# A change to a kernel

A Trainium2 kernel in Tile. Each change is traced through the code before it is run; then its result is given, and at the end why.

## The inputs

From the reference program:

~~~python
D_MODEL = 1024
BATCH = 1
SEQ = 128
DEPTH = 1
DEC_BATCH = 1
DEC_SEQ = 512
PAST_LEN = 128
GRID_W = 64
FFT_GROUPS = 4
FFT_GC = 128
FFT_W = FFT_GROUPS * FFT_GC
SGU_GROUPS = 4
SGU_GC = 128
SGU_W = SGU_GROUPS * SGU_GC
SGU_CHUNK = 128
GLA_H = 4
GLA_DK = 128
GLA_DV = 256
GLA_LR = 16
GLA_GATE_NORM = 16.0
GLA_CHUNK = 64
D_FF = 2816
N_BRANCH = 3
N_ADA = 6
LN_EPS = 1e-5
SPLITS = [FFT_W, SGU_W, SGU_W, GLA_H * GLA_DK, GLA_H * GLA_DK, GLA_H * GLA_DV, GLA_H * GLA_DV, 2 * GLA_LR, N_BRANCH * D_MODEL]
D_IN = sum(SPLITS)
kernel_name = "hybrid_fourier_sgu_gla_diffusion_step"
_first_inputs = setup_inputs
_narrow_inputs = setup_inputs
~~~

The reference program's inputs, by name, type and shape:

~~~text
x_prompt: float32 [1, 128, 1024]
x_sample: float32 [1, 512, 1024]
state_gla: float32 [1, 1, 2, 4, 128, 256]
c: float32 [1, 1024]
c_ctx: float32 [1024]
w_in: float32 [1, 1024, 7712]
b_merge: float32 [1, 3, 1024]
w_fft_out: float32 [1, 512, 1024]
sgu_g: float32 [1, 512]
sgu_ws: float32 [1, 4, 128, 128]
sgu_b: float32 [1, 4, 128]
w_sgu_out: float32 [1, 512, 1024]
gla_w2: float32 [1, 2, 16, 512]
gla_b: float32 [1, 2, 512]
gla_norm_g: float32 [1, 256]
w_gla_out: float32 [1, 1024, 1024]
w_o: float32 [1, 1024, 1024]
ln1_g: float32 [1, 1024]
ln1_b: float32 [1, 1024]
w_ada: float32 [1, 1024, 6144]
b_ada: float32 [1, 6144]
w_up: float32 [1, 1024, 5632]
w_dw: float32 [1, 3, 3, 2816]
b_dw: float32 [1, 2816]
w_down: float32 [1, 2816, 1024]
ln2_g: float32 [1, 1024]
ln2_b: float32 [1, 1024]
~~~

## The kernel

This version passes the check below. Parts that the changes do not touch are left out, as marked.

~~~python
import math
from contextlib import ExitStack
import numpy as np
import concourse.bass as bass
import concourse.tile as tile
from concourse import mybir
from concourse._compat import with_exitstack
F32 = mybir.dt.float32
F32R = mybir.dt.float32r
I32 = mybir.dt.int32
U32 = mybir.dt.uint32
AF = mybir.ActivationFunctionType
ALU = mybir.AluOpType
PSUM = bass.MemoryType.PSUM
P = 128
D = 1024
KT = D // P
TP = 128
TS = 512
T = TP + TS
NT = T // P
H = 4
DK = 128
DV = 256
LR = 16
CH = 64
DFF = 2816
NF = DFF // P
PARTS = [range(0, 6), range(6, 14), range(14, 22)]
N_CHUNKS = 152
VL = DV + 2 * LR
LAG = 12
AHEAD = 2
HOOK = 2, 7
FFT_FILL = 8, 2
MANUAL3 = {mybir.EngineType.PE, mybir.EngineType.DVE, mybir.EngineType.Activation}
GRID_W = 64
GRID_H = TS // GRID_W
NFQ = 258
EPS = 1e-5
ALPHA = 2.0 ** 0.25
MAGIC = float(0x5F3759DF - 0x400000 - 0x40000000)
HALVES = ((0, 320), (320, 320))
TILES = ((0, 384), (384, 256))
C_A, C_U, C_SV, C_Q, C_K, C_V, C_R, C_LR, C_GM = 0, 512, 1024, 1536, 2048, 2560, 3584, 4608, 4640
PB_ADA, PB_MERGE, PB_GLAB, PB_GNORM, PB_SGUG, PB_BDW, PB_WDW = 0, 32, 56, 64, 66, 70, 92
N_PAR = PB_WDW + 9 * NF
CI_ID, CI_MF, CI_MB, CI_SB, CI_S2 = 0, 128, 256, 384, 640
N_CST = CI_S2 + 2
# ... lines 50 to 83 left out
        for nh in range(2):
# ... lines 85 to 88 left out
def pack_params(w):
    def cols(v):
        v = v.reshape(-1)
        return v.reshape(v.size // P, P).T
    ba = w["b_ada"].reshape(6, D)
    gb = w["gla_b"].reshape(2, H, DK)
    return np.concatenate(
        [cols(ba[1]), cols(ba[0]), cols(ba[4]), cols(ba[3]), cols(w["b_merge"]), cols(gb),
         cols(w["gla_norm_g"]), cols(w["sgu_g"]), cols(w["b_dw"]), cols(w["w_dw"])],
        axis=1,
    )
# ... lines 100 to 103 left out
    same = (m // CH) == (l // CH)
# ... lines 105 to 123 left out
def layer_kernel(ctx, tc, wst, wada, par, cst, ftab, ttab, cond, x, state, sgub, wst_t, rows, bg, y, snew):
    nc = tc.nc
    V, A, PE = nc.vector, nc.scalar, nc.tensor
    plan = {}
    names = {"n": 0}
    def nm(s):
        names["n"] += 1
        return f"{s}_{names['n']}"
    cp = ctx.enter_context(tc.tile_pool(name="cp", bufs=1))
    strm = ctx.enter_context(tc.tile_pool(name="strm", bufs=2))
    hp = ctx.enter_context(tc.tile_pool(name="hp", bufs=16))
    gop = ctx.enter_context(tc.tile_pool(name="gop", bufs=16))
    mp = ctx.enter_context(tc.tile_pool(name="mp", bufs=8))
    pps = ctx.enter_context(tc.tile_pool(name="pps", bufs=2, space=PSUM))
    p1s = ctx.enter_context(tc.tile_pool(name="p1s", bufs=4, space=PSUM))
    def ppt(s="pp"):
        return pps.tile([P, 2, 512], F32, tag="pp", name=nm(s))
    def p1t(s="p1"):
        return p1s.tile([P, 512], F32, tag="p1", name=nm(s))
    def ht():
        return hp.tile([P, T], F32R, tag="h", name=nm("h"))
    def got(dt=F32R):
        return gop.tile([P, T], dt, tag="go", name=nm("go"))
    def mt():
        return mp.tile([P, T], F32, tag="m", name=nm("m"))
    def pv(pp):
        return pp[:, :, 0:320]
    def tv(t):
        return t.rearrange("p (a b) -> p a b", a=2)
    def low(out, src, hi):
        V.tensor_tensor(out, src, hi.bitcast(F32), op=ALU.subtract)
    def raw_chunk(src):
        r = strm.tile([P, 1024], F32, tag="raw", name=nm("raw"))
        nc.sync.dma_start(out=r, in_=src)
        return r
    def ada_chunk(pool, i):
        r = pool.tile([P, 4 * NFQ], F32, tag="rawa", bufs=2, name=nm("rawa"))
        nc.sync.dma_start(out=r[:, 0:1024], in_=wada[i])
        return r
    def raw_weights(*spec):
        i = plan.setdefault(spec, len(plan))
        return raw_chunk(wst[i])
    def chunk(*spec):
        return split(raw_weights(*spec))
    def split(r):
        wh = strm.tile([P, 1024], F32R, tag="wh", bufs=4, name=nm("wh"))
        wl = strm.tile([P, 1024], F32R, tag="wl", bufs=4, name=nm("wl"))
        A.copy(wh, r)
        low(wl, r, wh)
        return wh, wl
    def mm3(out, l, r, start, stop):
        PE.matmul(out, lhsT=l[0], rhs=r[0], start=start, stop=False)
        PE.matmul(out, lhsT=l[0], rhs=r[1], start=False, stop=False)
        PE.matmul(out, lhsT=l[1], rhs=r[0], start=False, stop=stop)
    def sl(pair, s):
        return pair[0][:, s], pair[1][:, s]
    def proj_cm(pp, w, acts, off=0):
        for _ in proj_steps(pp, w, acts, off):
            pass
    def proj_steps(pp, w, acts, off=0):
        n = len(acts)
        for o, (g0, gn) in zip((pp[:, 0], pp[:, 1]), HALVES):
            for k in range(n):
                mm3(o[:, 0:gn], sl(w, slice(off + k * P, off + (k + 1) * P)),
                    sl(acts[k], slice(g0, g0 + gn)), k == 0, k == n - 1)
                yield
    def proj_step(banks, w, acts, k):
        for o, (g0, gn) in zip(banks, HALVES):
            mm3(o[:, 0:gn], sl(w, slice(k * P, (k + 1) * P)), sl(acts[k], slice(g0, g0 + gn)),
                k == 0, k == KT - 1)
    def newton_steps(pool, var, n, pre, scale=1.0):
        hv = pool.tile([P, n], F32, tag=pre + "hv", name=nm(pre + "hv"))
        yy = pool.tile([P, n], F32, tag=pre + "y", name=nm(pre + "y"))
        tt = pool.tile([P, n], F32, tag=pre + "t", name=nm(pre + "t"))
# ... lines 198 to 213 left out
    def newton(pool, var, n, pre, scale=1.0):
        yy, steps = newton_steps(pool, var, n, pre, scale)
        for _ in steps:
            pass
        return yy
    def weave(*streams):
        streams = [iter(s_) for s_ in streams]
        while streams:
            for s_ in list(streams):
                try:
                    f = next(s_)
                except StopIteration:
                    streams.remove(s_)
                    continue
                if f is not None:
                    f()
    def stats(pool, src, pre):
        n = src.shape[1] // 512
        st = pool.tile([P, n, 6], F32, tag=pre + "st", name=nm(pre + "st"))
        mv = pool.tile([P, 2], F32, tag=pre + "mv", name=nm(pre + "mv"))
        for i in range(n):
            V.bn_stats(st[:, i, :], src[:, i * 512:(i + 1) * 512])
        V.bn_aggr(mv, st.rearrange("p a b -> p (a b)"))
        return mv[:, 0:1], newton(pool, mv[:, 1:2], 1, pre)
    def bc(ap, n):
        return ap.to_broadcast(list(ap.shape[:-1]) + [n])
    cs_t = cp.tile([P, N_CST], F32, name="cst")
    par_t = cp.tile([P, N_PAR], F32, name="par")
# ... lines 242 to 245 left out
    selb = cp.tile([P, 256], F32R, name="selb")
    half = cp.tile([P, 26], F32, name="half")
    mod = cp.tile([P, 2, KT, 4], F32, name="mod")
    csil = cp.tile([P, KT, 32], F32, name="csil")
    Tz = [cp.tile([P, P], F32, name=f"tz{i}") for i in range(2)]
    Uz = [cp.tile([P, P], F32, name=f"uz{i}") for i in range(2)]
    def pcol(base, i):
        return par_t[:, base + i:base + i + 1]
    def ada_cm(pool, which, j, raws, pa=None):
# ... lines 255 to 262 left out
        part = pool.tile([P, 256], F32, tag="adap", bufs=2, name=nm("adap"))
        A.copy(part, pa[:, 0:256])
        def spread():
            pb = pa[:, 256:260]
            for i in range(2):
                PE.matmul(pb[:, 2 * i:2 * i + 2], lhsT=part[:, i * P:(i + 1) * P], rhs=sel2,
                          start=True, stop=True)
            V.tensor_scalar(mod[:, which, j, 0:2], pb[:, 0:2], pcol(PB_ADA, 16 * which + j), 1.0,
                            op0=ALU.add, op1=ALU.add)
            V.tensor_scalar(mod[:, which, j, 2:4], pb[:, 2:4], pcol(PB_ADA, 16 * which + 8 + j), None,
                            op0=ALU.add)
        return spread
    def ada_row(pool, out, which, n0):
        pas, parts = {}, {}
        def step(g, nh, load):
            if g == 0:
                pas[nh] = p1t("adar")
            pa = pas[nh]
            for i, r in enumerate(load(n0 + nh * 4 + g)):
                PE.matmul(pa[32 * g:32 * g + 32, :], lhsT=csil[:, 2 * g + i, :], rhs=r,
                          start=(i == 0), stop=(i == 1))
        def take(nh):
            parts[nh] = pool.tile([P, 512], F32, tag="adar", bufs=2, name=nm("adar"))
            if nh:
                V.tensor_copy(parts[nh], pas[nh])
            else:
                A.copy(parts[nh], pas[nh])
        def finish(nh):
            part = parts[nh]
            brow = pool.tile([2, 512], F32, tag="brow", bufs=1, name=nm("brow"))
            nc.sync.dma_start(out=brow, in_=bg[which, nh * 512:(nh + 1) * 512].partition_broadcast(2))
            hi = pool.tile([P, 512], F32R, tag="adah", bufs=1, name=nm("adah"))
            lo = pool.tile([P, 512], F32R, tag="adal", bufs=1, name=nm("adal"))
            V.tensor_tensor(part[0:2, :], part[0:2, :], brow, op=ALU.add)
            A.copy(hi, part)
            low(lo, part, hi)
            for cd in range(2):
                pb = p1t("adab")
                PE.matmul(pb, lhsT=selb[:, cd * P:(cd + 1) * P], rhs=hi, start=True, stop=False)
                PE.matmul(pb, lhsT=selb[:, cd * P:(cd + 1) * P], rhs=lo, start=False, stop=True)
                A.copy(out[:, cd, nh * 512:(nh + 1) * 512], pb)
        return step, take, finish
    def ada_halves(r):
        return [r[:, i * 512:(i + 1) * 512] for i in range(2)]
    def ada_pair(i):
        pair = [mt()[:, 0:512] for _ in range(2)]
        for e, r in enumerate(pair):
            nc.sync.dma_start(out=r, in_=wada[i, :, e * 512:(e + 1) * 512])
        return pair
    def norm_stats(pool, a, sums, junk, pre):
        nmu = pool.tile([P, 1], F32, tag=pre + "nmu", name=nm(pre + "nmu"))
        ssq = pool.tile([P, 1], F32, tag=pre + "ssq", name=nm(pre + "ssq"))
        if len(sums) == 2:
            V.tensor_scalar(nmu, sums[0], sums[1], -1.0 / D, op0=ALU.add, op1=ALU.mult)
        else:
            V.tensor_scalar(nmu, sums[0], -1.0 / D, None, op0=ALU.mult)
        A.activation(junk, a, AF.Square, bias=nmu, accum_out=ssq)
        return nmu, newton(pool, ssq, 1, pre, 1.0 / D)
    def modulate(hi, tmp, src, which, k, cd, eng):
        sc = mod[:, which, k, cd:cd + 1]
        sh = mod[:, which, k, 2 + cd:3 + cd]
        A.activation(hi, src, AF.Identity, bias=sh, scale=sc)
        if eng is A:
            A.activation(tmp, src, AF.Identity, bias=sh, scale=sc)
        else:
            V.tensor_scalar(tmp, src, sc, sh, op0=ALU.mult, op1=ALU.add)
    A.preload_act_table_set("natural_log_exp_and_others")
    first = {}
    with tc.tile_pool(name="p0", bufs=1, reuse_waits="tile") as p0:
        xa = p0.tile([P, NT, D], F32, name="xa")
        cc = p0.tile([P, KT, 2], F32, name="cc")
        ce = p0.tile([P, KT, 2], F32, name="ce")
        zero = p0.tile([P, P], mybir.dt.bfloat16, name="zero")
        raws = {}
        def load_ada(k):
            for i in range(2):
                r = p0.tile([P, 1024], F32, tag="wa", bufs=6, name=nm("wa"))
                nc.sync.dma_start(out=r, in_=wada[2 * k + i])
                raws[k, i] = r
        def load_first(name, spec):
            r = raw_weights(*spec)
            wh = strm.tile([P, 1024], F32R, tag="wh", bufs=4, name=nm("wh"))
            wl = strm.tile([P, 1024], F32R, tag="wl", bufs=4, name=nm("wl"))
            first[name] = wh, wl
            fill[name] = r
# ... lines 348 to 370 left out
        def col(tag, n=1):
            return p0.tile([P, n], F32, name=nm(tag))
        def fill_h(name):
            A.copy(first[name][0], fill[name])
        def fill_l(name):
            low(first[name][1], fill[name], first[name][0])
        def turn_x(t):
            pp = ppt("xT")
            flat = pp.rearrange("p a b -> p (a b)")
            for k in range(KT):
                PE.transpose(flat[:, k * P:(k + 1) * P], xa[:, t, k * P:(k + 1) * P], ident)
            return flat
        def turn_halves(t):
            out = [p1t("xT"), p1t("xT")]
            for k in range(KT):
                PE.transpose(out[k // 4][:, (k % 4) * P:(k % 4 + 1) * P], xa[:, t, k * P:(k + 1) * P], ident)
            return out
        def warm(o, n):
            for _ in range(n):
                PE.matmul(o[:, 0:P], lhsT=zero, rhs=zero, start=True, stop=True)
        def make_h(k):
            tmp = p0.tile([P, T], F32, tag="htmp", bufs=2, name=nm("htmp"))
            hi, lo = ht(), ht()
            c = slice(k * P, (k + 1) * P)
            modulate(hi[:, 0:TP], tmp[:, 0:TP], xa[:, 0, c], 0, k, 0, V)
            v4 = lambda a: a[:, TP:].rearrange("p (t n) -> p t n", n=P)
            modulate(v4(hi), v4(tmp), xa[:, 1:NT, c], 0, k, 1, V)
            low(lo, tmp, hi)
            h.append((hi, lo))
        def bn(t):
            st = p0.tile([P, 2, 6], F32, name=nm("st"))
            mv = col("mv", 2)
            ops = [lambda i=i: V.bn_stats(st[:, i, :], xa[:, t, i * 512:(i + 1) * 512]) for i in range(2)]
            return mv, ops + [lambda: V.bn_aggr(mv, st.rearrange("p a b -> p (a b)"))]
        def sums(t):
            s_ = col("sum")
            junk = p0.tile([P, D], mybir.dt.bfloat16, tag="junk", bufs=1, name=nm("junk"))
            A.activation(junk, xa[:, t, :], AF.Identity, accum_out=s_)
            return s_, col("nmu"), col("var")
        def squares(t, s_, nmu, var):
            V.tensor_scalar(nmu, s_, -1.0 / (32 * D), None, op0=ALU.mult)
            junk = p0.tile([P, D], mybir.dt.bfloat16, tag="junk", bufs=1, name=nm("junk"))
            A.activation(junk, xa[:, t, :], AF.Square, bias=nmu, scale=1.0 / 32, accum_out=var)
        def apply_v(t, mu, rs):
            V.tensor_scalar(xa[:, t, :], xa[:, t, :], mu, rs, op0=ALU.subtract, op1=ALU.mult)
        def apply_a(t, nmu, rs):
            V.tensor_scalar(nmu, nmu, 32.0, rs, op0=ALU.mult, op1=ALU.mult)
            A.activation(xa[:, t, :], xa[:, t, :], AF.Identity, bias=nmu, scale=rs)
        ada = lambda k: ada_cm(p0, 0, k, [raws[k, i] for i in range(2)])
        with tc.manual_schedule(engines=MANUAL3):
# ... lines 421 to 429 left out
            mv0, ops = bn(0)
            weave(ops)
            r0, st = newton_steps(p0, mv0[:, 1:2], 1, "s0")
            weave(st, [lambda: V.tensor_scalar(ce, ce, 1.0, None, op0=ALU.add), lambda: V.reciprocal(ce, ce),
                       lambda: V.tensor_tensor(csil[:, :, 0:2], cc, ce, op=ALU.mult), None, None, None,
                       lambda: squares(1, *s1)])
# ... lines 436 to 438 left out
            mv2, ops = bn(2)
            weave(ops)
            r1, st1 = newton_steps(p0, s1[2], 1, "s1")
            r2, st2 = newton_steps(p0, mv2[:, 1:2], 1, "s2")
            mv4, ops = bn(4)
            weave(st1, st2, [None, lambda: squares(3, *s3)] + ops)
            apply_a(1, s1[1], r1)
            A.copy(xa[:, 0, :], t0)
            warm(wm, 72)
            r3, st3 = newton_steps(p0, s3[2], 1, "s3")
            r4, st4 = newton_steps(p0, mv4[:, 1:2], 1, "s4")
            weave([lambda: apply_v(2, mv2[:, 0:1], r2)], st3, st4)
            t2 = turn_halves(2)
            t1 = turn_x(1)
# ... lines 453 to 472 left out
            def v_step(k):
                w, c = first[f"vl{k // 3}"], k % 3 * VL
                for t in range(NT):
                    mm3(vb[t][:, 0:VL], sl(h[k], slice(t * P, (t + 1) * P)), sl(w, slice(c, c + VL)),
                        k == 0, k == KT - 1)
            def q_step(k):
                proj_step((qb[:, 0], qb[:, 1]), first["q"], h, k)
            def refill(name):
                fill_h(name)
                fill_l(name)
# ... lines 483 to 516 left out
    def more(n):
        while n and fill:
            try:
                next(fill[0])
                n -= 1
            except StopIteration:
                fill.pop(0)
    def run(g):
        for _ in g:
            pass
    def gate_steps(branch, j, pool=None):
        w = chunk("cm", "w_in", C_GM + branch * D + j * P)
        pp = ppt("gm")
        yield from proj_steps(pp, w, h)
        g = pool.tile([P, T], F32, tag="gate", bufs=3, name=nm("gate")) if pool else mt()
        A.activation(tv(g), pv(pp), AF.Tanh, bias=half[:, branch * 8 + j:branch * 8 + j + 1], scale=0.5)
        opened[branch, j] = g
    def gate(pool, branch, j):
        if (branch, j) not in opened:
            run(gate_steps(branch, j, pool))
        return opened.pop((branch, j))
    oT = []
    with tc.tile_pool(name="pg", bufs=1, reuse_waits="tile") as pg:
        def tmp_t():
            return pg.tile([P, T], F32, tag="tmp", bufs=3, name=nm("tmp"))
        def c10(t):
            return t.rearrange("p (c l) -> p c l", l=CH)
        def c5(t):
            return t.rearrange("p (s c l) -> p s c l", c=2, l=CH)
# ... lines 546 to 576 left out
        def gates(hd, dirs=range(2)):
            for d in dirs:
                run(gate_chain(hd, d))
        def scaled(hd, which, banks):
            s_, store = ((DK ** -0.5, qs), (1.0, ks))[which]
            dst = pg.tile([P, T], F32, tag="qk"[which], bufs=2, name=nm("qk"))
            store[hd] = dst
            if isinstance(banks, tuple):
                for o, (g0, gn) in zip(banks, HALVES):
                    A.mul(dst[:, g0:g0 + gn], o[:, 0:gn], s_)
            else:
                A.mul(tv(dst), pv(banks), s_)
        def proj_qk(hd, which, w=None):
            if w is None:
                w = chunk("cm", "w_in", (C_Q, C_K)[which] + hd * DK)
            pp = ppt("qkp")
            yield from proj_steps(pp, w, h)
            scaled(hd, which, pp)
        def keep_v(t, o, copy):
            vt = pg.tile([P, DV], F32, tag=f"v{t}", bufs=2, name=nm("v"))
            copy(vt, o)
            return vt
# ... lines 599 to 613 left out
        def proj_r(hd, i):
            w = early.pop(("r", hd, i), None) or chunk("cm", "w_in", C_R + hd * DV + i * P)
            pp = ppt("rp")
            yield from proj_steps(pp, w, h)
            sr = pg.tile([P, T], F32, tag="silr", bufs=2, name=nm("silr"))
            A.activation(tv(sr), pv(pp), AF.Tanh, scale=0.5)
            V.scalar_tensor_tensor(tv(sr), tv(sr), 1.0, pv(pp), op0=ALU.add, op1=ALU.mult)
            sils[hd, i] = sr
        def prepare_steps(hd):
            q, k = qs.pop(hd), ks.pop(hd)
            qx = pg.tile([P, NT, 6, CH], F32, tag="qx", name=nm("qx"))
# ... lines 625 to 627 left out
            for d in range(2):
                last = c10(g_[d])[:, :, CH - 1:CH] if d == 0 else c10(g_[d])[:, :, 0:1]
                dl.append(tmp_t())
                de.append(pg.tile([P, 2 * NT, 1], F32, tag="dec", bufs=4, name=nm("dec")))
# ... lines 632 to 644 left out
            for d in range(2):
                d2 = pg.tile([P, NT, 1], F32, tag="dec2", bufs=4, name=nm("dec2"))
# ... lines 647 to 661 left out
        def prepare(hd):
            run(prepare_steps(hd))
        os2 = {}
        def attend(hd, hooks=()):
# ... lines 666 to 668 left out
            S = [{}, {}]
            for d in range(2):
                s0 = pg.tile([P, DV], F32, tag=f"S{d}{1 if d == 0 else 4}", name=nm("S"))
# ... lines 672 to 674 left out
            def turn(s):
                p1 = p1t("kdTp")
                for d in range(2):
                    PE.transpose(p1[:, d * P:(d + 1) * P], kds[d][:, s * P:(s + 1) * P], ident)
                kdT[s] = pg.tile([P, 256], F32, tag="kdT", bufs=4, name=nm("kdT"))
                A.copy(kdT[s], p1[:, 0:256])
            def advance(d, s):
                p1 = p1t("dS")
                PE.matmul(p1[:, 0:DV], lhsT=kdT[s][:, d * P:(d + 1) * P], rhs=v[s], start=True, stop=True)
                if s == 0:
                    so = pg.tile([P, DV], F32, tag="jk", bufs=1, name=nm("so"))
                    A.copy(so, p1[:, 0:DV])
                    nc.sync.dma_start(out=snew[d, hd], in_=so)
                else:
                    n = s + 1 if d == 0 else s - 1
                    sn = pg.tile([P, DV], F32, tag=f"S{d}{n}", name=nm("S"))
                    V.scalar_tensor_tensor(sn, S[d][s], dec2[d][:, s], p1[:, 0:DV], op0=ALU.mult, op1=ALU.add)
                    S[d][n] = sn
            ats = {}
            def scores(s):
# ... lines 695 to 704 left out
                at = pg.tile([P, P], F32, tag="at", bufs=2, name=nm("at"))
                V.tensor_tensor(at, tz, uz, op=ALU.add)
                ats[s] = at
            ms = pg.tile([P, NT], F32, tag="ms", bufs=2, name=nm("ms"))
            os_ = {}
            def output(s):
                po = p1t("op")
                PE.matmul(po[:, 0:DV], lhsT=ats[s], rhs=v[s], start=True, stop=(s == 0))
                if s:
                    PE.matmul(po[:, 0:DV], lhsT=qx[:, s, 0:2, :], rhs=S[0][s], start=False, stop=False)
                    PE.matmul(po[:, 0:DV], lhsT=qx[:, s, 4:6, :], rhs=S[1][s], start=False, stop=True)
                ot = pg.tile([P, DV], F32, tag=f"o{s}", name=nm("o"))
                V.tensor_copy(ot, po[:, 0:DV])
                jk = pg.tile([P, DV], F32, tag="jk", bufs=1, name=nm("jk"))
                A.activation(jk, po[:, 0:DV], AF.Square, scale=1.0 / 16, accum_out=ms[:, s:s + 1])
                os_[s] = ot
            def go(*ops):
                for f, *a_ in ops:
                    f(*a_)
                more(1)
                hooks["n"] = hooks.get("n", 0) + 1
                if hooks["n"] in hooks:
                    gates(*hooks[hooks["n"]])
                    more(1)
# ... lines 729 to 834 left out
    def merge(g, pp, j):
        if len(m) <= j:
            m.append(g)
            V.scalar_tensor_tensor(tv(g), tv(g), 1.0, pv(pp), op0=ALU.add, op1=ALU.mult)
        else:
            V.scalar_tensor_tensor(tv(g), tv(g), 1.0, pv(pp), op0=ALU.add, op1=ALU.mult)
            V.tensor_tensor(m[j], m[j], g, op=ALU.add)
    with tc.tile_pool(name="pf", bufs=1, reuse_waits="tile") as pf:
# ... lines 843 to 848 left out
        ft = pf.tile([P, 512], F32, name="ftab")
        nc.sync.dma_start(out=ft, in_=ftab)
        csh = pf.tile([P, 256], F32R, name="csh")
        csl = pf.tile([P, 256], F32R, name="csl")
# ... lines 853 to 855 left out
        for i in range(2):
            r = pf.tile([P, 4 * NFQ], F32, tag="rawa", bufs=2, name=nm("ttr"))
            nc.sync.dma_start(out=r, in_=ttab[i])
            a = pf.tile([P, 4 * NFQ], F32R, name=f"tth{i}")
            b = pf.tile([P, 4 * NFQ], F32R, name=f"ttl{i}")
# ... lines 861 to 866 left out
        def mix_in(g):
            w = chunk("cm", "w_in", C_A + g * P)
            pp = ppt("fa")
            yield from proj_steps(pp, w, h)
            ah = pf.tile([P, T], F32R, tag="ah", bufs=1, name=nm("ah"))
            al = pf.tile([P, T], F32R, tag="al", bufs=1, name=nm("al"))
            A.copy(tv(ah), pv(pp))
            low(tv(al), pv(pp), tv(ah))
            mixed[g] = ah, al
        def channel_dft(g):
            pq = {}
            for t in (1, 2, 3, 4, 0):
# ... lines 879 to 882 left out
                if t == 0:
                    pr = pf.tile([P, 256], F32, tag="pq0", bufs=1, name=nm("pq0"))
                    A.copy(pr, p1[:, 0:256])
                    pq[t] = pr
                else:
                    ph = pf.tile([P, 256], F32R, tag=f"pqh{t}", bufs=1, name=nm("pqh"))
                    pl = pf.tile([P, 256], F32R, tag=f"pql{t}", bufs=1, name=nm("pql"))
# ... lines 890 to 893 left out
        def token_dft(pq):
            aft = pf.tile([P, T], F32, tag="aft", bufs=1, name=nm("aft"))
# ... lines 896 to 907 left out
            us = pf.tile([P, NFQ], F32, tag="us", bufs=1, name=nm("us"))
# ... lines 909 to 927 left out
        w2_ = None
        for j in range(KT):
            ada_cm(pf, 1, j, [ada_chunk(pf, 16 + 2 * j + i) for i in range(2)])()
            g = gate(pf, 0, j)
            if j % 2 == 0:
                w2_ = chunk("cm2", "w_fft_out", j * P)
            pp = ppt()
            proj_cm(pp, w2_, af, off=(j % 2) * 512)
            merge(g, pp, j)
    wo = {}
    def wide(*spec):
        r = raw_weights(*spec)
        out = []
        for nh in range(2):
            c = r[:, nh * 512:(nh + 1) * 512]
            hi, lo = got()[:, 0:512], got()[:, 0:512]
            A.copy(hi, c)
            low(lo, c, hi)
            out.append((hi, lo))
        return out
    def halves(w):
        return [sl(w, slice(i * 512, (i + 1) * 512)) for i in range(2)]
    def wo_wide(kk):
        wo[kk] = wide("tm", "w_o", 0, 1024, kk)
    def wo_chunk(kk):
        wo[kk] = halves(chunk("tm", "w_o", 0, 1024, kk))
    late = ctx.enter_context(tc.tile_pool(name="late", bufs=1, reuse_waits="tile"))
    g1 = late.tile([P, 2, D], F32, tag="g12", name="g1")
    ada_step, ada_take, ada_finish = ada_row(late, g1, 0, 32)
    with tc.tile_pool(name="psg", bufs=1, reuse_waits="tile") as pq_:
        wsT = pq_.tile([P, 4, P], F32, name="wsT")
        nc.sync.dma_start(out=wsT, in_=wst_t)
        sb_bc = pq_.tile([P, 4, P], F32, name="sbbc")
        nc.sync.dma_start(out=sb_bc, in_=sgub.partition_broadcast(P))
        wv = [chunk("tm", "w_in", C_SV, 512, 2 * g) for g in range(4)]
        vn = []
        for t in range(NT):
            p1 = p1t()
            for kk in range(KT):
                c0 = (kk % 2) * 512
                mm3(p1, sl(h[kk], slice(t * P, (t + 1) * P)), sl(wv[kk // 2], slice(c0, c0 + 512)),
                    kk == 0, kk == KT - 1)
            vt = pq_.tile([P, 512], F32, tag=f"sv{t}", name=nm("sv"))
            A.activation(vt, p1, AF.Gelu_apprx_tanh)
            mu, rs = stats(pq_, vt, "sg")
            V.tensor_scalar(vt, vt, mu, rs, op0=ALU.subtract, op1=ALU.mult)
            vn.append(vt)
        pr = []
        for g in range(4):
            w = chunk("cm", "w_in", C_U + g * P)
            pp = ppt()
            proj_cm(pp, w, h)
            u = pq_.tile([P, T], F32, tag="u", bufs=2, name=nm("u"))
            A.activation(tv(u), pv(pp), AF.Gelu_apprx_tanh)
            pm = ppt()
            flat = pm.rearrange("p a b -> p (a b)")
            for t in range(NT):
                PE.matmul(flat[:, t * P:(t + 1) * P], lhsT=vn[t][:, g * P:(g + 1) * P], rhs=wsT[:, g, :],
                          start=True, stop=True)
            vm = pq_.tile([P, T], F32, tag="vm", bufs=2, name=nm("vm"))
            sb = sb_bc[:, g:g + 1, :].to_broadcast([P, NT, P])
            V.scalar_tensor_tensor(vm.rearrange("p (n q) -> p n q", q=P),
                                   flat[:, 0:T].rearrange("p (n q) -> p n q", q=P),
                                   pcol(PB_SGUG, g), sb, op0=ALU.mult, op1=ALU.add)
            V.tensor_tensor(u, u, vm, op=ALU.mult)
            hi, lo = got(), got()
            A.copy(hi, u)
            low(lo, u, hi)
            pr.append((hi, lo))
        for j in range(KT):
            ada_step(j % 4, j // 4, lambda i: ada_halves(ada_chunk(pq_, i)))
            if j % 4 == 3:
                ada_take(j // 4)
                ada_finish(j // 4)
            g = gate(pq_, 1, j)
            if j % 2 == 0:
                w2_ = chunk("cm2", "w_sgu_out", j * P)
            pp = ppt()
            proj_cm(pp, w2_, pr, off=(j % 2) * 512)
            merge(g, pp, j)
            if j >= 5 and j < 7:
                wo_wide(j - 5)
    mm_ = []
    for j in range(KT):
        hi, lo = ht(), ht()
        A.mul(hi, m[j], 0.5)
        V.scalar_tensor_tensor(lo, m[j], 0.5, hi.bitcast(F32), op0=ALU.mult, op1=ALU.subtract)
        mm_.append((hi, lo))
    accp = ctx.enter_context(tc.tile_pool(name="acc", bufs=1, reuse_waits="tile"))
    acc = [accp.tile([P, D], F32, name=f"acc{t}") for t in range(NT)]
    h2 = []
    xn = {}
    up = {}
    landed = {}
    with tc.tile_pool(name="pl", bufs=1, reuse_waits="tile") as pl:
        lng = pl.tile([P, D], F32, name="lng")
        lnb = pl.tile([P, D], F32, name="lnb")
        nc.sync.dma_start(out=lng, in_=rows[0].partition_broadcast(P))
        nc.sync.dma_start(out=lnb, in_=rows[1].partition_broadcast(P))
        pso = {}
        def mix(t, order, part=range(KT)):
            if part[0] == 0:
                pp = ppt("wo")
                pso[t] = [pp[:, 0], pp[:, 1]]
            for n in part:
                kk = order[n]
                for nh in range(2):
                    mm3(pso[t][nh], sl(mm_[kk], slice(t * P, (t + 1) * P)), wo[kk][nh], n == 0, n == KT - 1)
        sums = {}
        def evac(t, part=range(2)):
            cd = 0 if t == 0 else 1
            if part[0] == 0:
                xt = pl.tile([P, D], F32, tag="xr", bufs=2, name=nm("xr"))
                nc.sync.dma_start(out=xt, in_=x[t * P:(t + 1) * P, :])
                sums[t] = pl.tile([P, 3], F32, tag="sums", bufs=3, name=nm("sums")), xt
            sm_, xt = sums[t]
            a = acc[t]
            for nh in part:
                c = slice(nh * 512, (nh + 1) * 512)
                V.tensor_tensor(a[:, c], pso[t][nh], g1[:, cd, c], op=ALU.mult)
                V.scalar_tensor_tensor(a[:, c], xt[:, c], ALPHA, a[:, c], op0=ALU.mult, op1=ALU.add,
                                       accum_out=sm_[:, nh:nh + 1])
        def norm(t):
            a = acc[t]
            sm_, xt = sums[t]
            nm2 = pl.tile([P, 1], F32, tag="nm2", bufs=2, name=nm("nm2"))
            for pre in ("s1", "s2"):
                nmu = pl.tile([P, 1], F32, tag=pre + "nmu", bufs=2, name=nm(pre + "nmu"))
                ssq = pl.tile([P, 1], F32, tag=pre + "ssq", bufs=2, name=nm(pre + "ssq"))
                if pre == "s1":
                    V.tensor_scalar(nmu, sm_[:, 0:1], sm_[:, 1:2], -1.0 / D, op0=ALU.add, op1=ALU.mult)
                else:
                    V.tensor_scalar(nmu, sm_[:, 2:3], -1.0 / D, None, op0=ALU.mult)
                yield
                A.activation(xt, a, AF.Square, bias=nmu, accum_out=ssq)
                if pre == "s1":
                    V.scalar_tensor_tensor(a, a, nmu, lng, op0=ALU.add, op1=ALU.mult)
                yield
                rs, steps = newton_steps(pl, ssq, 1, pre + str(t % 2), 1.0 / D)
                yield from steps
                if pre == "s1":
                    V.scalar_tensor_tensor(a, a, rs, lnb, op0=ALU.mult, op1=ALU.add, accum_out=sm_[:, 2:3])
                    yield
            V.tensor_tensor(nm2, nmu, rs, op=ALU.mult)
            yield
            xn[t] = [mt(), mt()] if t < 3 else [xt[:, 0:512], xt[:, 512:]]
            for nh in range(2):
                if nh == 0 or t < 3:
                    A.activation(xn[t][nh][:, 0:512], a[:, nh * 512:(nh + 1) * 512], AF.Identity, bias=nm2, scale=rs)
                else:
                    V.tensor_scalar(xn[t][nh][:, 0:512], a[:, nh * 512:(nh + 1) * 512], nmu, rs,
                                    op0=ALU.add, op1=ALU.mult)
        def turn_xn(t0, t1, ks):
            n = (t1 - t0) * P
            p1 = p1t("xT2")
            for i, k in enumerate(ks):
                for t in range(t0, t1):
                    PE.transpose(p1[:, i * n + (t - t0) * P:i * n + (t - t0 + 1) * P],
                                 xn[t][k // 4][:, (k % 4) * P:(k % 4 + 1) * P], ident)
            return {k: p1[:, i * n:(i + 1) * n] for i, k in enumerate(ks)}
        def channel(t0, t1, k, src, eng):
            n = (t1 - t0) * P
            c = slice(t0 * P, t1 * P)
            if k == len(h2):
                h2.append((got(), got()))
            tmp = pl.tile([P, 256], F32, tag="htmp", bufs=4, name=nm("htmp"))
            hi, lo = h2[k]
            modulate(hi[:, c], tmp[:, 0:n], src[k], 1, k, 0 if t0 == 0 else 1, eng)
            low(lo[:, c], tmp[:, 0:n], hi[:, c])
        def open_up(j, i):
            if j == 2:
                r = raw_weights("cm", "w_up", i * DFF + j * P)
                w = []
                for e in range(2):
                    hi, lo = ht(), ht()
                    A.copy(hi[:, 0:512], r[:, e * 512:(e + 1) * 512])
                    low(lo[:, 0:512], r[:, e * 512:(e + 1) * 512], hi[:, 0:512])
                    w += [sl((hi, lo), slice(n * P, (n + 1) * P)) for n in range(4)]
                up[j, i] = w, []
                return
            w = chunk("cm", "w_up", i * DFF + j * P)
            if j == 0:
                pp = ppt("up")
                up[j, i] = w, [pp[:, 0], pp[:, 1]]
            else:
                up[j, i] = w, [p1t("up")]
        def land(j, i, gi):
            if (j, i) not in landed:
                landed[j, i] = mt()
            g0, gn = TILES[gi]
            A.copy(landed[j, i][:, g0:g0 + gn], up[j, i][1][gi][:, 0:gn])
        def first_up(gi, i, ks=range(KT), js=range(2)):
            g0, gn = TILES[gi]
            for k in ks:
                for j in js:
                    w, o = up[j, i]
                    if gi == len(o):
                        o.append(p1t("up"))
                    mm3(o[gi][:, 0:gn], w[k] if j == 2 else sl(w, slice(k * P, (k + 1) * P)),
                        sl(h2[k], slice(g0, g0 + gn)), k == 0, k == KT - 1)
        for kk in range(4, KT):
            wo_chunk(kk)
        for kk in range(2, 4):
            wo_wide(kk)
        for t in range(NT - 1):
            mix(t, [0, 1, 4, 5, 6, 7, 2, 3])
            if t < 3:
                evac(t)
                weave(norm(t))
        order = [4, 5, 6, 7, 0, 1, 2, 3]
        t0 = lambda k, e: channel(0, 1, k, x0, e)
        t1 = lambda k, e: channel(1, 3, k, x1, e)
        def tick(n):
            for _ in range(n):
                for g in list(back):
                    if next(g, back) is back:
                        back.remove(g)
        with tc.manual_schedule(engines=MANUAL3):
            mix(4, order, range(0, 6))
            evac(3)
            for j in range(2):
                open_up(j, 0)
            x0 = turn_xn(0, 1, range(4))
            x1 = turn_xn(1, 3, (0, 1))
            x1.update(turn_xn(1, 3, (2, 3)))
            mix(4, order, range(6, KT))
            for k in range(4):
                t0(k, A)
                t1(k, V)
            first_up(0, 0, range(0, 1))
            x0 = turn_xn(0, 1, range(4, KT))
            first_up(0, 0, range(1, 2))
            x1 = turn_xn(1, 3, (4, 5))
            first_up(0, 0, range(2, 3))
            x1.update(turn_xn(1, 3, (6, 7)))
            evac(4, (0,))
            for k in (4, 5):
                t0(k, A)
                t1(k, V)
            open_up(0, 1)
            for k in (6, 7):
                t0(k, A)
                t1(k, V)
            first_up(0, 0, range(3, KT))
            evac(4, (1,))
            open_up(1, 1)
            land(1, 0, 0)
            g2 = late.tile([P, 2, D], F32, tag="g12", name="g2")
            ada_step, ada_take, ada_finish = ada_row(late, g2, 1, 40)
            first_up(0, 1)
            back = [norm(3), norm(4)]
            tick(2)
            open_up(2, 0)
            for g in range(4):
                ada_step(g, 0, ada_pair)
            first_up(0, 0, range(KT), (2,))
            tick(9)
            open_up(2, 1)
            land(1, 1, 0)
            ada_take(0)
            first_up(0, 1, range(KT), (2,))
            tick(3)
            land(2, 0, 0)
            tick(99)
            def last_channels(k):
                x3 = turn_xn(3, 5, (k, k + 1))
                for e in range(2):
                    channel(3, 5, k + e, x3, V if e else A)
            for k in range(0, KT, 2):
                last_channels(k)
                if k == 2:
                    land(2, 1, 0)
            for g in range(4):
                ada_step(g, 1, ada_pair)
            first_up(1, 0, range(KT), (0,))
            first_up(1, 1, range(KT), (0,))
            ada_take(1)
            for j in (1, 2):
                for i in range(2):
                    first_up(1, i, range(KT), (j,))
        for j in range(3):
            for i in range(2):
                land(j, i, 1)
                if j == 0:
                    land(j, i, 0)
        for nh in range(2):
            ada_finish(nh)
    with tc.tile_pool(name="pu", bufs=1, reuse_waits="tile") as pu:
        lng = pu.tile([P, D], F32, name="lng2")
        lnb = pu.tile([P, D], F32, name="lnb2")
        nc.sync.dma_start(out=lng, in_=rows[2].partition_broadcast(P))
        nc.sync.dma_start(out=lnb, in_=rows[3].partition_broadcast(P))
        def expand(j):
            at = []
            for i in range(2):
                if (j, i) in landed:
                    a = landed.pop((j, i))
                else:
                    a = mt()
                    w = chunk("cm", "w_up", i * DFF + j * P)
                    pp = ppt("up")
                    proj_cm(pp, w, h2)
                    A.copy(tv(a), pv(pp))
                at.append(a)
            a, gt = at
            cv = mt()
            def tap(r, c):
                return pcol(PB_WDW, (r * 3 + c) * NF + j)
            V.tensor_scalar(cv, a, tap(1, 1), pcol(PB_BDW, j), op0=ALU.mult, op1=ALU.add)
            for c, (o0, o1, i0) in ((0, (1, TP, 0)), (2, (0, TP - 1, 1))):
                V.scalar_tensor_tensor(cv[:, o0:o1], a[:, i0:i0 + o1 - o0], tap(1, c), cv[:, o0:o1],
                                       op0=ALU.mult, op1=ALU.add)
            ag = a[:, TP:].rearrange("p (r c) -> p r c", c=GRID_W)
            cg = cv[:, TP:].rearrange("p (r c) -> p r c", c=GRID_W)
            for r in range(3):
                for c in range(3):
                    if r == 1 and c == 1:
                        continue
                    r0, r1 = max(0, 1 - r), GRID_H - max(0, r - 1)
                    c0, c1 = max(0, 1 - c), GRID_W - max(0, c - 1)
                    V.scalar_tensor_tensor(cg[:, r0:r1, c0:c1],
                                           ag[:, r0 + r - 1:r1 + r - 1, c0 + c - 1:c1 + c - 1],
                                           tap(r, c), cg[:, r0:r1, c0:c1], op0=ALU.mult, op1=ALU.add)
            A.activation(cv, cv, AF.Gelu_apprx_tanh)
            V.tensor_tensor(cv, cv, gt, op=ALU.mult)
            hi, lo = ht(), ht()
            A.copy(hi, cv)
            low(lo, cv, hi)
            return hi, lo
        def contract(pr, ws, t, c0, cn, first, accum=None):
            cd = 0 if t == 0 else 1
            p1 = p1t("dn")
            n = len(pr)
            o = c0 % 512
            for i in range(n):
                mm3(p1[:, 0:cn], sl(pr[i], slice(t * P, (t + 1) * P)), sl(ws[i // 2][i % 2], slice(o, o + cn)),
                    i == 0, i == n - 1)
            c = slice(c0, c0 + cn)
            ftmp = pu.tile([P, 512], F32, tag="ftmp", bufs=2, name=nm("ftmp"))
            V.tensor_tensor(ftmp[:, 0:cn], p1[:, 0:cn], g2[:, cd, c], op=ALU.mult)
            if accum is None:
                V.scalar_tensor_tensor(acc[t][:, c], acc[t][:, c], ALPHA if first else 1.0, ftmp[:, 0:cn],
                                       op0=ALU.mult, op1=ALU.add)
            else:
                V.scalar_tensor_tensor(acc[t][:, c], ftmp[:, 0:cn], 1.0, acc[t][:, c], op0=ALU.mult, op1=ALU.add,
                                       accum_out=accum)
        for part in PARTS[:-1]:
            pr = []
            for j in part:
                pr.append(expand(j))
            for nh in range(2):
                ws = [halves(chunk("tm", "w_down", nh * 512, 512, j)) for j in part[::2]]
                for t in range(NT):
                    contract(pr, ws, t, nh * 512, 512, part is PARTS[0])
        part = PARTS[-1]
        pr = [expand(j) for j in part]
        ws = [[halves(chunk("tm", "w_down", 0, 512, j)) for j in part[::2]],
              [wide("tm", "w_down", 512, 512, j) for j in part[::2]]]
        sums, stat = {}, {}
        def finish(t, nmu, steps):
            a = acc[t]
            halves_ = [slice(i * 512, (i + 1) * 512) for i in range(2)]
            rs, st = steps
            weave(st, [None, None] + [
                lambda c=c: V.scalar_tensor_tensor(a[:, c], a[:, c], nmu, lng[:, c], op0=ALU.add, op1=ALU.mult)
                for c in halves_])
            for c in halves_:
                V.scalar_tensor_tensor(a[:, c], a[:, c], rs, lnb[:, c], op0=ALU.mult, op1=ALU.add)
                nc.sync.dma_start(out=y[t * P:(t + 1) * P, c], in_=a[:, c])
        def last_down(t, nh):
            if t < NT - 1:
                if nh == 0:
                    sums[t] = pu.tile([P, 2], F32, tag="sums", bufs=NT, name=nm("sums"))
                sm_ = sums[t]
                contract(pr, ws[nh], t, nh * 512, 512, False, sm_[:, nh:nh + 1])
                if nh == 0:
                    return
                junk = pu.tile([P, D], mybir.dt.bfloat16, tag="junk", bufs=1, name=nm("junk"))
                nmu = pu.tile([P, 1], F32, tag="nmu", bufs=2, name=nm("nmu"))
                ssq = pu.tile([P, 1], F32, tag="ssq", bufs=2, name=nm("ssq"))
                V.tensor_scalar(nmu, sm_[:, 0:1], sm_[:, 1:2], -1.0 / D, op0=ALU.add, op1=ALU.mult)
                A.activation(junk, acc[t], AF.Square, bias=nmu, accum_out=ssq)
                finish(t, nmu, newton_steps(pu, ssq, 1, "s3", 1.0 / D))
                return
            if nh == 0:
                stat["st"] = pu.tile([P, 4, 6], F32, name="st4")
            st = stat["st"]
            for i in range(2):
                c0 = nh * 512 + i * 256
                contract(pr, ws[nh], t, c0, 256, False)
                V.bn_stats(st[:, 2 * nh + i, :], acc[t][:, c0:c0 + 256])
            if nh:
                mv = pu.tile([P, 2], F32, name="mv4")
                nmu = pu.tile([P, 1], F32, tag="nmu", bufs=2, name=nm("nmu"))
                V.bn_aggr(mv, st.rearrange("p a b -> p (a b)"))
                V.tensor_scalar(nmu, mv[:, 0:1], -1.0, None, op0=ALU.mult)
                finish(t, nmu, newton_steps(pu, mv[:, 1:2], 1, "s3"))
        for t, nh in [(0, 0), (1, 0), (0, 1), (1, 1)] + [(t, nh) for t in range(2, NT) for nh in range(2)]:
            last_down(t, nh)
    assert len(plan) == N_CHUNKS
    return list(plan)
def kernel(**inputs):
    import concourse.bacc as _bacc
    from concourse.bass_utils import run_bass_kernel_spmd as _run
    a = {k: np.asarray(v) for k, v in inputs.items()}
    w = {k: v[0] for k, v in a.items() if k not in ("x_prompt", "x_sample", "state_gla", "c", "c_ctx")}
    cst, ftab, ttab = const_tables()
    cond = np.stack([a["c_ctx"], a["c"][0]], axis=-1).reshape(KT, P, 2).transpose(1, 0, 2)
    ba = w["b_ada"].reshape(6, D)
    ins = {
        "wst": np.zeros((N_CHUNKS, P, 1024), np.float32),
        "wada": pack_ada(w["w_ada"]),
        "par": pack_params(w),
        "cst": cst,
        "ftab": ftab,
        "ttab": ttab,
        "cond": cond,
        "x": np.concatenate([a["x_prompt"][0], a["x_sample"][0]], axis=0),
        "state": a["state_gla"][0, 0],
        "sgub": w["sgu_b"],
        "wst_t": w["sgu_ws"].transpose(2, 0, 1),
        "rows": np.stack([w["ln1_g"], w["ln1_b"], w["ln2_g"], w["ln2_b"]]),
        "bg": np.stack([ba[2], ba[5]]),
    }
    nc = _bacc.Bacc("TRN2", target_bir_lowering=False, num_devices=1)
    arrays, args = {}, []
    for name, v in ins.items():
        v = np.ascontiguousarray(v)
        arrays[f"in_{name}"] = v
        args.append(nc.dram_tensor(f"in_{name}", v.shape, mybir.dt.from_np(v.dtype), kind="ExternalInput").ap())
    args.append(nc.dram_tensor("out_y", (T, D), F32, kind="ExternalOutput").ap())
    args.append(nc.dram_tensor("out_s", (2, H, DK, DV), F32, kind="ExternalOutput").ap())
    with tile.TileContext(nc) as tc:
        plan = layer_kernel(tc, *args)
    arrays["in_wst"] = pack_weights(w, plan)
    r = _run(nc, [arrays], core_ids=[0]).results[0]
    y = r["out_y"]
    return y[:TP][None], y[TP:][None], r["out_s"][None, None]
~~~

## The check

Each version is built for the chip and then run in the instruction-level simulator with its race detector on. The run must end, and the outputs must be finite and agree with the reference within bounds. A version can fail by a data race, a semaphore race, a deadlock, NaN or inf, wrong values, a read of memory that it has not written, or a refusal by the build. The simulator fills memory that was never written with NaN and refuses most reads of bytes that still belong to an earlier tile. Tile gives a tile its slot at its first write; tiles of one tag take their slots in the order in which the code first writes them, while other ready work may be reordered; a deadlock over slots is found when the kernel is built. The race detector takes semaphore waits and drains, with what follows from them, as order. Queue order serves between TensorE's matmuls and transposes, except in the row-tile case below; on another engine it does not order a compute instruction's write after an earlier compute instruction's read, whatever the distance. It also counts as data races, when nothing orders them, two engines on one PSUM bank and 32-partition quadrant, reads included; two matmuls from different row tiles of one tiling mode into one bank and quadrant; and two Pool instructions in which different Q7 cores both read or both write the same 16 partitions, the cores being counted from each operand's start partition. A wait on an engine's compute instruction covers its earlier compute instructions. Most reads of SBUF or PSUM bytes last written under another tensor's name are refused, padding included.

## Change 1, to the kernel above

~~~diff
--- before.py
+++ after.py
@@ -1125,15 +1125,24 @@
                         o.append(p1t("up"))
                     mm3(o[gi][:, 0:gn], w[k] if j == 2 else sl(w, slice(k * P, (k + 1) * P)),
                         sl(h2[k], slice(g0, g0 + gn)), k == 0, k == KT - 1)
+        g2 = late.tile([P, 2, D], F32, tag="g12", name="g2")
+        ada_step, ada_take, ada_finish = ada_row(late, g2, 1, 40)
         for kk in range(4, KT):
             wo_chunk(kk)
         for kk in range(2, 4):
             wo_wide(kk)
         for t in range(NT - 1):
             mix(t, [0, 1, 4, 5, 6, 7, 2, 3])
+            if t < 2:
+                for g in range(4):
+                    ada_step(g, t, ada_pair)
+                ada_take(t)
             if t < 3:
                 evac(t)
-                weave(norm(t))
+                if t:
+                    weave(norm(t - 1))
+            if t == 2:
+                weave(norm(2))
         order = [4, 5, 6, 7, 0, 1, 2, 3]
         t0 = lambda k, e: channel(0, 1, k, x0, e)
         t1 = lambda k, e: channel(1, 3, k, x1, e)
@@ -1172,19 +1181,14 @@
             evac(4, (1,))
             open_up(1, 1)
             land(1, 0, 0)
-            g2 = late.tile([P, 2, D], F32, tag="g12", name="g2")
-            ada_step, ada_take, ada_finish = ada_row(late, g2, 1, 40)
             first_up(0, 1)
             back = [norm(3), norm(4)]
             tick(2)
             open_up(2, 0)
-            for g in range(4):
-                ada_step(g, 0, ada_pair)
             first_up(0, 0, range(KT), (2,))
             tick(9)
             open_up(2, 1)
             land(1, 1, 0)
-            ada_take(0)
             first_up(0, 1, range(KT), (2,))
             tick(3)
             land(2, 0, 0)
@@ -1197,11 +1201,8 @@
                 last_channels(k)
                 if k == 2:
                     land(2, 1, 0)
-            for g in range(4):
-                ada_step(g, 1, ada_pair)
             first_up(1, 0, range(KT), (0,))
             first_up(1, 1, range(KT), (0,))
-            ada_take(1)
             for j in (1, 2):
                 for i in range(2):
                     first_up(1, i, range(KT), (j,))
~~~

### Trace

1. The diff, hunk by hunk.
- Hunk 1a: `g2 = late.tile(..., tag="g12")` and `ada_row(late, g2, 1, 40)` move above the `wo_chunk` loop. `g1` has the same tag in a pool with bufs=1.
- Hunk 1b: in the loop over t, `ada_step(g, t, ada_pair)` for g in 0..3 and then `ada_take(t)` run for t=0,1. They touch tag `m` (8 slots), one `p1` bank (4 slots), and tag `adar` (2 slots) in `late`.
- Hunk 1c: `norm(t)` after `evac(t)` becomes `norm(t - 1)` for t=1,2, plus `norm(2)` at t=2. It touches `xr` (2), `sums` (3), `s1nmu`/`s2nmu`/`nm2` (2), and the newton tags.
- Hunk 2: the old tile call, the first four `ada_step` calls and `ada_take(0)` leave the manual region.
- Hunk 3: the second four steps and `ada_take(1)` leave it.

2. Does creating `g2` early take `g1` away from `evac`? The reads of `g1` are `V.tensor_tensor(a[:, c], pso[t][nh], g1[:, cd, c], ...)`, for t=0..4, all now after the `late.tile` call. `g2` is first written by `A.copy(out[:, cd, nh * 512:...], pb)` in `ada_finish`, which still runs after the manual region and so after `evac(4, (1,))`. A slot is given at first write, so the wait for `g1` is taken at `ada_finish`, where all readers of `g1` already stand earlier in the code. `evac` names `g1` and `contract` names `g2`, so no Python rebinding changes either one. The slot is safe.

3. Closures. `ada_row` makes fresh `pas` and `parts` dictionaries. The old `ada_step` for `g1` was last used in the psg block, where `ada_finish(0)` and `ada_finish(1)` ran at j=3 and j=7. The final `for nh in range(2): ada_finish(nh)` finds `parts[0]` and `parts[1]` of the new dictionary, filled at t=0 and t=1. The loads are 40+0..3 and 40+4..7, the same eight `wada` entries as before.

4. Are `parts` safe until `ada_finish`? Tag `adar` in `late` has two slots. Both of `g1`'s parts were last read in its `ada_finish`. The new part 0 and part 1 take the two slots, and no third is written before they are used. Each copy writes all 128 partitions from a bank where g=0..3 filled quadrants 0-31 up to 96-127, 512 columns each. Nothing unwritten is read.

5. PSUM content of `pas[nh]`. For g=0: `start=(i == 0)`, `stop=(i == 1)` into partitions 0:32. For g=1: partitions 32:64, and so on to 96:128. The Trainium skill's PSUM page says the clear covers the bank times the quadrants written, so each g clears only its own quadrant. K is 128 for every matmul, so these are column tiles of a single row tile. The copy by ACT (t=0) or DVE (t=1) reads the bank after the matmuls through the tile dependency. `mix` works in `pp` banks, different tiles. No collision follows.

6. Tag `m`, 8 slots. Before the loop, the merged `m[j]` are last read by `A.mul(hi, m[j], 0.5)` and the `V.scalar_tensor_tensor(lo, ...)`. Can the early pairs get slots? t=0: pairs for g=0..3 need 8 slots, each free once its `m[j]` reads are done. t=1: 8 more, each free when the t=0 matmuls have read theirs. Those matmuls need only `csil`, the DMA and one `p1` slot, nothing from `norm`. Then `xn[0]` (2), `xn[1]` (2) and `xn[2]` (2) take slots after the pairs are read. No pair waits for an `xn` tile, which is easier than before, when the pairs came after the `xn` tiles and while `landed` tiles were live.

7. Tag `m` in the manual region. Live at entry: six `xn` tiles. `land(1, 0, 0)` is the 7th and `land(1, 1, 0)` the 8th. `land(2, 0, 0)` is a 9th; by then both `turn_xn` calls for t=0 and all for t=1,2 stand earlier on PE, so six slots are free. `land(2, 1, 0)` and the two for j=0 fit: six landed in all. `norm(3)` and `norm(4)` use `xt` halves, so they take none. Closed with room.

8. Bytes in `m` slots. Pairs write and read 0:512 only. `xn` is written 0:512 and read up to (3+1)*128 = 512. `landed` gets 0:384 and 384:640 before `expand` reads it whole. No stale column is read.

9. Tag `p1`, 4 slots. In the loop `pas[0]` holds one and is released by its copy; then `pas[1]`. With `mix` in `pps`, nothing else competes there apart from later transposes. In the manual region two tiles are gone from the sequence. At its tail, `first_up(1, i, ..., (j,))` for j=1,2 opens four banks, for (1,0), (1,1), (2,0), (2,1). Earlier `xT2` banks are read by `channel` before them, and the gi=0 banks were landed. The removed tiles could only have occupied slots, never supplied data to the others. `ada_finish` takes its `adab` banks after the `land(j, i, 1)` calls. No cycle.

10. Tag `xr`, 2 slots, with `norm` delayed. First writes: evac(0) xt0, evac(1) xt1, evac(2) xt2, evac(3) xt3, evac(4) xt4. Does xt2 wait for something emitted later? Its slot is xt0's, last touched in `norm(0)` by `A.activation(xt, a, AF.Square, ...)`, emitted at t=1, before evac(2). xt3 needs xt1, and `norm(1)` is emitted at t=2. xt4 needs xt2, and `norm(2)` is also emitted at t=2. All precede. `norm(0)` depends on nothing of evac(2), so no loop arises.

11. Tag `sums`, 3 slots. sums[3] needs sums[0], whose last read `sm_[:, 2:3]` is in `norm(0)`. sums[4] needs sums[1], read in `norm(1)`. Both come earlier. The `norm` bodies still run whole, one after another, 0, 1, 2, so the two-slot `s1nmu`, `s2nmu`, `nm2` and newton tags `s10`/`s11` see their old order. `newton_steps` is partly left out, but its call order is unchanged.

12. `pso` and `acc`. mix(2) at `pps` takes mix(0)'s slot, read by evac(0), already emitted; mix(3) needs evac(1). `norm` touches only `acc[t-1]`, while `evac(t)` writes `acc[t]`. Disjoint tiles.

13. Removed waits in the manual region. `ada_take(0)` (ACT) and `ada_take(1)` (DVE) waited only on their own matmuls, and no other data passed through them. Remaining consumers get tracked dependencies of their own. New operands are the same fp32 SBUF and PSUM kinds, legal for PE, ACT and DVE. No pool gains a tag or slot, so space is unchanged.

14. Weighing. Every moved piece keeps its producer before its consumer. The riskiest access is the read of `g1` in `evac` after `g2` has been created under the same one-slot tag; it is closed by `g2`'s first write standing in `ada_finish`, after the last `evac`. The second is the `xr` rotation, closed by `norm(t - 1)` standing before the next use of that slot. The forecast is that the version passes.

Verdict before the run: it passes the check (chance of passing: 90 in 100).

### Result

The version passed the check.

## Why change 1 passed

A near version deadlocked:

~~~text
DeadlockException: Deadlock detected!
Tile g2_6975 (needed by I-7196, InstTensorCopy from kernel.py::303) is waiting for a slot of tag 'g12' of pool 'late' (bufs=1); all of that tag's slots are held by g1_5616.
Tile raw_1227_7748 (needed by I-7749, InstDMACopy from kernel.py::157) is waiting for a slot of tag 'raw' of pool 'strm' (bufs=2); all of that tag's slots are held by raw_1204_7620, raw_1216_7679.
Tile xT2_1172_7495 (needed by I-7496, InstMatmult from kernel.py::1085) is waiting for a slot of tag 'p1' of pool 'p1s' (bufs=4); all of that tag's slots are held by adab_1111_7193, adab_1112_7197, adab_1132_7302, adab_1133_7306.
[cut]
~~~

From that version to this one:

~~~diff
--- before.py
+++ after.py
@@ -1141,5 +1141,4 @@
                 evac(t)
                 if t:
-                    ada_finish(t - 1)
                     weave(norm(t - 1))
             if t == 2:
@@ -1213,4 +1212,6 @@
                 if j == 0:
                     land(j, i, 0)
+        for nh in range(2):
+            ada_finish(nh)
     with tc.tile_pool(name="pu", bufs=1, reuse_waits="tile") as pu:
         lng = pu.tile([P, D], F32, name="lng2")
~~~

The fragile point is the one-slot tag `g12`. `g2` shares it with `g1`, which `evac` still reads through t=4. A tile takes its slot at first write, so the early `late.tile(...)` call is harmless. `g2` is first written by `A.copy(out[:, cd, nh * 512:(nh + 1) * 512], pb)` in `ada_finish`. Here that runs from the loop `for nh in range(2): ada_finish(nh)`, after `evac(4, (1,))`.

The near version called `ada_finish(t - 1)` at t=1 and t=2. There `g2_6975` waits while `g1_5616` holds all of `g12`, and I-7196 is an InstTensorCopy, likely the first of those copies. Each finish takes two `adab` banks, so two finishes hold the four `p1` slots that the message lists. `xT2_1172_7495` then cannot get a bank. The last reads of `g1`, in `evac(4, (0,))` and `evac(4, (1,))`, stand behind `turn_xn` calls in the manual schedule. That likely closes the ring: copy, `g1` readers, transpose, `adab` bank, copy. The listed `raw` wait is likely a consequence.

The deciding rule, a slot at first write, comes from the stated check, and the place of the last readers of `g1` from the code; the message shows that `g1` still holds the slot. Besides the `late.tile` call and `ada_row`, only the steps and takes moved early, and they write `m` tiles, `p1` banks and `adar` tiles, never `g2`.

The trace in hindsight. Step 2 decided it: it separated the `late.tile` call from the first write in `ada_finish`, placed after `evac(4, (1,))`. Step 9 correctly noted that the `adab` banks come after the `land(j, i, 1)` calls.

Step 12 is false in "`norm` touches only `acc[t-1]`". At t=2 the added `weave(norm(2))` also works on `acc[2]`. It stands after `evac(2)` in the code and is tracked, so the conclusion stands.

Step 11 rested partly on the left-out lines of `newton_steps`, and said so. The pass settles for the build and simulator the doubts on the `m`, `p1`, `xr` and `sums` rotations. A chip was not run.

To carry over. When a tile in a one-slot tag is created earlier, find its first write and the last read or write of the tile before it, and check that no write, nor a PSUM bank waiting on it, moves ahead of that access where the access needs them or stands behind work that does.
